# A change to a kernel

A Trainium2 kernel in Tile. Each change is traced through the code before it is run; then its result is given, and at the end why.

## The inputs

From the reference program:

~~~python
D_MODEL = 1024
BATCH = 1
SEQ = 1024
DEPTH = 1
N_META = 16
D_MIX = D_MODEL
EPS = 1e-6
DIFF_HEADS = 4
DIFF_QK_DIM = 64
DIFF_V_DIM = 2 * DIFF_QK_DIM
DIFF_WIDTH = DIFF_HEADS * DIFF_V_DIM
ATTN_BLOCK = 128
REL_BUCKETS = 32
REL_MAX_DIST = 128
HGRN_HEADS = 4
HGRN_EXPAND = 128
HGRN_WIDTH = D_MIX - DIFF_WIDTH
HGRN_HEAD_V = HGRN_WIDTH // HGRN_HEADS
HGRN_KDIM = HGRN_HEADS * HGRN_EXPAND
HGRN_CHUNK = 16
COL_SIZES = [DIFF_HEADS * 2 * DIFF_QK_DIM,
             DIFF_HEADS * 2 * DIFF_QK_DIM,
             DIFF_WIDTH,
             HGRN_KDIM,
             HGRN_KDIM,
             HGRN_WIDTH,
             HGRN_WIDTH]
IN_COLS = sum(COL_SIZES)
SPLITS = [int(s) for s in np.cumsum(COL_SIZES)[:-1]]
D_FF = 2816
CONV_WIDTH = 3
kernel_name = "hymba_diffattn_hgrn2_convffn_layer"
_drawn_inputs = setup_inputs
def setup_inputs(seed: int = 0) -> dict:
    key = jax.random.key(seed)
    ks = jax.random.split(key, 17)
    f32 = jnp.float32
    def nrm(k, shape, s):
        return jax.random.normal(k, shape, f32) * s
    def gain(k, shape):
        return 1.0 + 0.02 * jax.random.normal(k, shape, f32)
    return {
        "x": nrm(ks[0], (BATCH, SEQ, D_MODEL), 1.0),
        "meta_tokens": nrm(ks[1], (N_META, D_MODEL), 1.0),
        "rel_bias_table": nrm(ks[2], (REL_BUCKETS, DIFF_HEADS), 0.5),
        "hgrn_lb_logits": nrm(ks[3], (DEPTH + 1, HGRN_KDIM), 0.1),
        "ln_mix_pre": gain(ks[4], (DEPTH, D_MODEL)),
        "ln_mix_post": gain(ks[5], (DEPTH, D_MODEL)),
        "w_in": nrm(ks[6], (DEPTH, D_MODEL, IN_COLS), D_MODEL ** -0.5),
        "diff_lambda": nrm(ks[7], (DEPTH, 4, DIFF_QK_DIM), 0.1),
        "diff_subln": gain(ks[8], (DEPTH, DIFF_V_DIM)),
        "hgrn_gnorm": gain(ks[9], (DEPTH, HGRN_HEAD_V)),
        "w_out": nrm(ks[10], (DEPTH, D_MIX, D_MODEL), D_MIX ** -0.5),
        "ln_ffn_pre": gain(ks[11], (DEPTH, D_MODEL)),
        "ln_ffn_post": gain(ks[12], (DEPTH, D_MODEL)),
        "w_ffn_up": nrm(ks[13], (DEPTH, D_MODEL, 2 * D_FF), D_MODEL ** -0.5),
        "ffn_conv_w": nrm(ks[14], (DEPTH, CONV_WIDTH, 2 * D_FF), CONV_WIDTH ** -0.5),
        "ffn_conv_b": nrm(ks[15], (DEPTH, 2 * D_FF), 0.01),
        "w_ffn_down": nrm(ks[16], (DEPTH, D_FF, D_MODEL), D_FF ** -0.5),
    }
def setup_inputs(seed=0):
    import zlib
    import numpy as np
    out = dict(_drawn_inputs(seed))
    spreads = {}
    factors = {'ln_mix_post': 3.299,
     'diff_subln': 4.154,
     'hgrn_gnorm': 5.17,
     'ln_ffn_pre': 3.39,
     'ln_ffn_post': 4.999,
     'ffn_conv_b': 6.939}
    for name, (base, spread) in spreads.items():
        noise = np.random.default_rng([zlib.crc32(name.encode()), seed]).standard_normal(out[name].shape)
        drawn = base * np.exp(spread * noise) if base else spread * noise
        out[name] = __import__('jax').numpy.asarray(drawn.astype(out[name].dtype))
    for name, factor in factors.items():
        out[name] = (out[name] * factor).astype(out[name].dtype)
    return out
~~~

## The kernel

This version passes the check below. Parts that the changes do not touch are left out, as marked.

~~~python
import math
from contextlib import ExitStack, nullcontext
import concourse.bass as bass
import concourse.tile as tile
from concourse import mybir
from concourse._compat import with_exitstack
from concourse.masks import make_identity
F32 = mybir.dt.float32
F32R = mybir.dt.float32r
U8 = mybir.dt.uint8
AF = mybir.ActivationFunctionType
ALU = mybir.AluOpType
AX = mybir.AxisListType
PSUM = bass.MemoryType.PSUM
P = 128
META = 16
SEQ = 1024
L = META + SEQ
D = 1024
KD = D // P
DFF = 2816
NF = DFF // P
HEADS = 4
NBLK = 9
EPS = 1e-6
BIG = 9.0e18
NEG = -3.0e38
GROUPS = [(0, 3), (3, 6), (6, 9)]
WN = [258, 256]
C0 = [0, 514]
FA, FH, FO = 840, 800, 740
def start(i):
    return 0 if i == 0 else META + P * (i - 1)
def rows(i):
    return META if i == 0 else P
class Ordered:
    def __init__(self, tc, engine, state):
        self.tc, self.engine, self.state = tc, engine, state
    def __getattr__(self, name):
        call = getattr(self.engine, name)
        def issue(*args, **kw):
            ins = call(*args, **kw)
            return self.tc.keep_in_program_order(ins) if self.state["ordered"] else ins
        return issue
def interleave(dense, sides, fill, lead=0):
    sides = list(sides)
    live = True
    def feed(budget):
        nonlocal live
        while live and budget > 0:
            c = next(dense, False)
            if c is False:
                live = False
            elif c is None:
                return
            else:
                budget -= c
    feed(lead)
    while sides:
        for s in list(sides):
            c = next(s, False)
            if c is False:
                sides.remove(s)
                continue
            feed(fill * (c or 1))
    feed(1e12)
@with_exitstack
def layer_kernel(ctx: ExitStack, tc: tile.TileContext, x, meta, table, lbl, gpre, gpost, win,
                 lamv, subln, gnorm, wout, gfpre, gfpost, wup, cw, cb, wdown, onehot, masks, out):
    nc = tc.nc
    state = {"ordered": False}
    V, A = Ordered(tc, nc.vector, state), Ordered(tc, nc.scalar, state)
    G = Ordered(tc, nc.gpsimd, state)
    T, SY = nc.tensor, nc.sync
    def pool(name, bufs, side="left", space=None):
        kw = {"side": side} if space is None else {"space": space}
        cm = tc.tile_pool(name=name, bufs=bufs, reuse_waits="tile", **kw)
        return cm, cm.__enter__()
    def close(*cms):
        for cm in cms:
            cm.__exit__(None, None, None)
# ... lines 82 to 88 left out
    def const(shape, name, dt=F32):
        return cp.tile(shape, dt, tag=name, name=name)
# ... lines 91 to 101 left out
    nlam = const([P, 1], "nlam")
    cwt = const([P, 2 * NF, 3], "cwt")
    cbt = const([P, 2 * NF], "cbt")
    m0 = const([P, 2, KD, 2], "m0", F32R)
    hsc = dp.tile([SEQ, D], F32, tag="hsc", name="hsc")
    gsc = dp.tile([DFF, SEQ], F32, tag="gsc", name="gsc")
    tsc = dp.tile([4, DFF // 2, 512], F32, tag="tsc", name="tsc")
    msc = dp.tile([NBLK, P, 2, KD * P], F32, tag="msc", name="msc")
    rsc = dp.tile([HEADS, P * 384], F32, tag="rsc", name="rsc")
    def ps_in(name):
        return pp.tile([P, 512], F32, tag="ip", name=name, bufs=deep["ip"])
    def ps_m(name):
        return pp.tile([P, 512], F32, tag="m", name=name, bufs=deep["m"])
    def ps_s(name):
        return pp.tile([P, 2, 512], F32, tag="S", name=name)
    def split(hi, lo, raw, eng=None, after=None):
        A.copy(hi, raw)
        with nullcontext() if after is None else tc.issue_after(after.ins):
            (eng or G).tensor_tensor(lo, raw, hi.bitcast(F32), op=ALU.subtract)
    def load_split(src, name, where=None, bufs=4):
        raw = wp.tile([P, 512], F32, tag="wr", name=f"wr_{name}", bufs=3)
        hi = (where or wp).tile([P, 512], F32R, tag="wh", name=f"wh_{name}", bufs=bufs)
        lo = (where or wp).tile([P, 512], F32R, tag="wl", name=f"wl_{name}", bufs=bufs)
        last_load.append(SY.dma_start(raw, src))
        split(hi, lo, raw)
        return hi, lo
    def rstd_of(dst, ss, n):
        A.activation(dst, ss, AF.Ln, bias=eps[: dst.shape[0]], scale=1.0 / n)
        A.activation(dst, dst, AF.Exp, scale=-0.5)
    mx_cm, mxp = pool("mix", 1)
    def long_tile(name):
        return mxp.tile([P, 8, WN[0]], F32, tag="X0", name=name).rearrange("p a c -> p (a c)")
    def parts_tile(name):
        return mxp.tile([P, 2, 384], F32R, tag="ms", name=f"ms{name}", bufs=2)
    def parts_store(k, b0, b1, m, off):
        n = b1 - b0
        for l in range(2):
            SY.dma_start(msc[b0:b1, :, l, P * k:P * k + P].rearrange("b p c -> p b c"),
                         m[:, l, off:off + P * n].bitcast(F32).rearrange("p (b c) -> p b c", c=P))
    ws_cm, wsp = pool("wdsums", 6)
    at_cm, atp = pool("at", 1)
    ahi = atp.tile([P, KD, L], F32R, tag="ahi", name="ahi")
    alo = atp.tile([P, KD, L], F32R, tag="alo", name="alo")
    last_load = []
    def down_sums():
        def load(k):
            with tc.issue_after(last_load[-1].ins):
                for nm, kk, half in (("11", k, 0), ("12", k, 1), ("22", k + NF // 2, 1), ("21", k + NF // 2, 0)):
                    b[nm] = wsp.tile([P, 512], F32, tag="wd", name=f"wd{nm}_{k}")
                    SY.dma_start(b[nm], wdown[P * kk: P * (kk + 1), 512 * half: 512 * (half + 1)])
        b = {}
        load(0)
        yield
        yield
        for k in range(NF // 2):
            for j, d, p_, q_ in ((0, "11", "12", "11"), (2, "12", "22", "12"), (1, "22", "22", "11"), (3, "21", "21", "22")):
                V.tensor_tensor(b[d], b[p_], b[q_], op=ALU.subtract)
                with tc.issue_after(last_load[-1].ins):
                    SY.dma_start(tsc[j][P * k: P * (k + 1)], b[d])
                yield
            if k + 1 < NF // 2:
                load(k + 1)
                yield
    wd_sums = down_sums()
    at_p_cm, ap_ = pool("attn", 1, "right")
    z_cm, zp = pool("pre", 2, "right")
    def load_m(m, name, where=None, bufs=4):
        return [load_split(win[m][:, 512 * c: 512 * (c + 1)], f"{name}_{c}", where, bufs) for c in range(2)]
    def proj_group(g, parts, name, evac):
        b0, b1 = GROUPS[g]
        t0, t1 = start(b0), start(b1 - 1) + P
        n = t1 - t0
        pt = ps_in(f"pi_{name}_{g}")
        for k in range(KD):
            yield from proj_step(pt[:, :n], parts, k, t0, t1, lambda: evac(g, b0, b1, t0, t1, pt[:, :n]))
    def proj_step(pt, parts, k, t0, t1, evac):
        cost = max(115.0, 0.42 * (t1 - t0))
        hi, lo = parts[k // 4]
        s = slice(P * (k % 4), P * (k % 4 + 1))
        T.matmul(pt, hi[:, s], ahi[:, k, t0:t1], start=(k == 0), stop=False)
        yield cost
        T.matmul(pt, hi[:, s], alo[:, k, t0:t1], start=False, stop=False)
        yield cost
        T.matmul(pt, lo[:, s], ahi[:, k, t0:t1], start=False, stop=(k == KD - 1))
        if k == KD - 1:
            evac()
        yield cost
    gb = zp.tile([P, D], F32, tag="gb", name="gb", bufs=1)
    ones = zp.tile([P, 384], F32, tag="rb", name="ones", bufs=1)[:1, :P]
    G.memset(ones, 1.0)
    xts, xss = {}, {}
    def spare_tile(tag):
        return mxp.tile([P, 8, WN[0]], F32, tag=tag, name=f"{tag}_in").rearrange("p a c -> p (a c)")
    def load_x(i, where=None):
        xts[i] = zp.tile([P, D], F32, tag="xt", name=f"xt{i}", bufs=3) if where is None else where
        SY.dma_start(xts[i][: rows(i)], meta if i == 0 else x[P * (i - 1): P * i, :])
    def pre_stat(i):
        r = rows(i)
        xss[i] = zp.tile([P, D], F32, tag="xs", name=f"xs{i}", bufs=3)
        ss = zp.tile([P, 1], F32, tag="ss", name=f"ss{i}", bufs=3)
        A.activation(xss[i][:r], xts[i][:r], AF.Square, accum_out=ss[:r])
        rstd_of(ss[:r], ss[:r], D)
        return ss
    def pre_scale(i, half, ss):
        r = rows(i)
        cs = slice(512 * half, 512 * half + 512)
        V.scalar_tensor_tensor(xss[i][:r, cs], xts[i][:r, cs], ss[:r], gb[:r, cs], ALU.mult, ALU.mult)
    def pre_turn(i, half, pt):
        r = rows(i)
        for j in range(4):
            k = 4 * half + j
            T.transpose(pt[:, j * r:(j + 1) * r], xss[i][:r, P * k: P * (k + 1)], ident[:r, :r])
        pv = pt[:, : 4 * r].rearrange("p (k t) -> p k t", k=4)
        return pv, slice(4 * half, 4 * half + 4), slice(start(i), start(i) + r)
    def pre_hi(pv, ks, s):
        return A.copy(ahi[:, ks, s], pv)
    def pre_lo(pv, ks, s):
        return V.tensor_tensor(alo[:, ks, s], pv, ahi[:, ks, s].bitcast(F32), op=ALU.subtract)
    def pre_block(i):
        with tc.issue_after(last_hi.ins):
            ss = pre_stat(i)
        for half in range(2):
            pre_scale(i, half, ss)
        outs = [pre_turn(i, half, ps_m(f"px{i}_{half}")) for half in range(2)]
        for out_ in outs:
            pre_hi(*out_)
        for out_ in outs:
            pre_lo(*out_)
        yield
    def smalls():
        lg = zp.tile([P, 2, HEADS], F32, tag="lg", name="lg", bufs=1)
# ... lines 233 to 238 left out
        lmx = zp.tile([P, HEADS], F32, tag="lmx", name="lmx", bufs=1)
        V.tensor_tensor(lmx, lg[:, 0], lg[:, 1], op=ALU.max)
        for l in range(2):
            V.tensor_tensor(lg[:, l], lg[:, l], lmx, op=ALU.subtract)
        A.activation(lg, lg, AF.Exp)
        V.tensor_tensor(lmx, lg[:, 0], lg[:, 1], op=ALU.add)
# ... lines 245 to 248 left out
    def bias_tables():
        lv = zp.tile([P, 4, 64], F32, tag="lv", name="lv", bufs=1)
        SY.dma_start(lv, lamv.to_broadcast([P, 256]))
        le = zp.tile([P, 2], F32, tag="le", name="le", bufs=1)
# ... lines 253 to 255 left out
        A.activation(le, le, AF.Exp)
        V.tensor_tensor(nlam, le[:, 1:2], le[:, 0:1], op=ALU.subtract)
        V.tensor_scalar(nlam, nlam, -(0.8 - 0.6 * math.exp(0.0)), None, ALU.add)
        oh = zp.tile([32, 384], F32, tag="oh", name="oh", bufs=1)
        SY.dma_start(oh, onehot)
        tb = zp.tile([32, HEADS], F32, tag="tb", name="tb", bufs=1)
        SY.dma_start(tb, table)
        tbb = zp.tile([32, HEADS, P], F32, tag="tbb", name="tbb", bufs=1)
        V.tensor_copy(tbb, tb.rearrange("b (h o) -> b h o", o=1).to_broadcast([32, HEADS, P]))
        for h in range(HEADS):
            pt = ps_m(f"pb{h}")
            T.matmul(pt[:, :384], tbb[:, h], oh, start=True, stop=True)
            rb = zp.tile([P, 384], F32, tag="rb", name=f"rb{h}", bufs=1)
            V.tensor_copy(rb, pt[:, :384])
            V.tensor_scalar(rb[:, :256], rb[:, :256], rb[:, 0:1], None, ALU.subtract)
            G.memset(rb[:, 256:], NEG)
            SY.dma_start(rsc[h].rearrange("(p c) -> p c", p=P), rb)
            yield
    def to_nat(dst, srcT, b0, b1, name):
        pt = ps_m(f"pn_{name}")
        j0 = max(b0, 1)
        off = start(j0) - start(b0)
        n = b1 - j0
        if b0 == 0:
            T.transpose(pt[:, 256:384], srcT[:, :P], ident)
        for j in range(n):
            T.transpose(pt[:, P * j: P * (j + 1)], srcT[:, off + P * j: off + P * (j + 1)], ident)
        if b0 == 0:
            A.copy(dst[:META, 0], pt[:META, 256:384])
        A.copy(dst[:, j0:b1], pt[:, : P * n].rearrange("p (j c) -> p j c", c=P))
    def sigmoid(dst, e, src):
        A.activation(e, src, AF.Exp, scale=-1.0)
        V.tensor_scalar(e, e, BIG, None, ALU.min)
        A.activation(e, e, AF.Ln, bias=one)
        A.activation(dst, e, AF.Exp, scale=-1.0)
    late = []
    carry = []
    halved = [None]
    def carried():
        tails = list(carry)
        carry.clear()
        return tails
    def hgrn_in(h):
        t = {
            "f": hp.tile([P, L], F32, tag="f", name=f"f{h}"),
            "kr": hp.tile([P, L], F32, tag="kr", name=f"kr{h}"),
            "vn": hp.tile([P, NBLK, P], F32, tag="vn", name=f"vn{h}"),
            "q": long_tile(f"hq{h}")[:, :L],
            "h": h,
        }
        G.memset(t["vn"][:, 0], 0.0)
        def ev_f(g, b0, b1, t0, t1, pt):
            fs = t["f"][:, t0:t1]
            sigmoid(fs, t["kr"][:, t0:t1], pt)
            A.activation(t["kr"][:, t0:t1], fs, AF.Identity, bias=omlb[:, h:h + 1], scale=nomlb[:, h:h + 1])
            A.activation(fs, fs, AF.Identity, bias=lb[:, h:h + 1], scale=omlb[:, h:h + 1])
        def ev_q(g, b0, b1, t0, t1, pt):
            A.mul(t["q"][:, t0:t1], pt, 128 ** -0.5)
        def ev_i(g, b0, b1, t0, t1, pt):
            ht = hp.tile([P, 384], F32, tag="ht", name=f"ht{h}_{g}", bufs=3)
            A.copy(ht[:, : t1 - t0], pt)
            late.append((t["vn"], ht, b0, b1, f"vh{h}_{g}"))
        def ev_g(g, b0, b1, t0, t1, pt):
            if g == 0:
                t["gate"] = hp.tile([P, L], F32, tag="gate", name=f"gate{h}")
            s = hp.tile([P, 384], F32, tag="sg", name=f"sg{h}_{g}")[:, : t1 - t0]
            sigmoid(s, s, pt)
            V.tensor_tensor(t["gate"][:, t0:t1], pt, s, op=ALU.mult)
        return t, [(16 + h, f"hf{h}", ev_f), (12 + h, f"hq{h}", ev_q), (20 + h, f"hi{h}", ev_i), (24 + h, f"hg{h}", ev_g)]
    def flush():
        while late:
            to_nat(*late.pop(0))
    def hgrn_head(t, done=None):
        h, f, kr, vn = t["h"], t["f"], t["kr"], t["vn"]
        big = range(1, NBLK)
        t1 = hp.tile([P, L // 2], F32, tag="tt", name=f"tt{h}")
        t2 = hp.tile([P, 384], F32, tag="ht", name=f"t2{h}", bufs=3)[:, : L // 4]
        tree = [f, t1, t2]
        a32 = hp.tile([P, 384], F32, tag="sg", name=f"a32{h}")[:, :256].rearrange("p (n c) -> p n c", n=8)
        def q(t0, t1_):
            return t["q"][:, t0:t1_]
        def halve(src, dst):
            pr = src.rearrange("p (b two) -> p b two", two=2)
            halved[0] = G.tensor_tensor(dst, pr[:, :, 0], pr[:, :, 1], op=ALU.mult)
        halve(f, t1)
        halve(t1, t2)
        def diag():
            pt = ps_m(f"pd{h}")
            for b in big:
                for g in range(4):
                    r0 = start(b) + 32 * g
                    T.matmul(pt[32 * g:32 * g + 32, 32 * (b - 1):32 * b], kr[:, r0:r0 + 32], q(r0, r0 + 32), start=True, stop=True)
            T.matmul(pt[:META, 256:272], kr[:, :META], q(0, META), start=True, stop=True)
            V.tensor_tensor(q(0, L), q(0, L), f, op=ALU.mult)
            V.tensor_tensor(a32, pt[:, :256].rearrange("p (n c) -> p n c", n=8),
                            ident32.rearrange("p (o c) -> p o c", o=1).to_broadcast([P, 8, 32]), op=ALU.mult)
            V.tensor_tensor(am[:META, 8, :META], pt[:META, 256:272], ident32[:META, :META], op=ALU.mult)
# ... lines 353 to 410 left out
        def chain(g):
# ... lines 412 to 414 left out
            kn = hp.tile([P, 3, P], F32, tag="ht", name=f"kn{nm}", bufs=3)
# ... lines 416 to 424 left out
            for c in range(nn):
                b = b0 + c
                ns = hp.tile([P, P], F32, tag="st", name=f"st{nm}_{c}", bufs=5)
# ... lines 428 to 461 left out
    def norm_tiles(nm):
        return (hp.tile([P, 3, P], F32, tag="on", name=f"on{nm}", bufs=2),
                hp.tile([P, 8], F32, tag="nss", name=f"nss{nm}", bufs=2))
    def normed(k, b0, src, on, ss, C, n, gain, nm, raw=None, gate=None):
# ... lines 466 to 474 left out
        W = start(b0 + n - 1) + rows(b0 + n - 1) - start(b0)
# ... lines 476 to 483 left out
        def halves(hi, lo, cols):
            A.copy(hi, raw[:, cols])
            V.tensor_tensor(lo, raw[:, cols], hi.bitcast(F32), op=ALU.subtract)
# ... lines 487 to 495 left out
    kl = [ap_.tile([P, L], F32R, tag=f"kl{m}", name=f"kl{m}") for m in range(2)]
    for m in range(2):
        G.memset(kl[m][64 * (1 - m): 64 * (2 - m)].bitcast(F32), 0.0)
    az = [ap_.tile([P, P], F32, tag=f"az{m}", name=f"az{m}") for m in range(2)]
    for m in range(2):
        G.memset(az[m], 0.0)
    def attn_in(h):
        qs = [ap_.tile([P, L], F32R, tag=f"q{m}", name=f"q{m}_{h}") for m in range(2)]
        ks = [ap_.tile([P, L], F32R, tag=f"k{m}", name=f"k{m}_{h}") for m in range(2)]
        vn = ap_.tile([P, NBLK, P], F32, tag="avn", name=f"avn{h}")
        G.memset(vn[:, 0], 0.0)
        rr = ap_.tile([P, 256], F32, tag="rr", name=f"rr{h}")
        own = [slice(0, 64), slice(64, 128)]
        oth = [slice(64, 128), slice(0, 64)]
        def ev_q(g, b0, b1, t0, t1, pt):
            for m in range(2):
                A.mul(qs[m][own[m], t0:t1], pt[own[m]], 0.125)
                V.scalar_tensor_tensor(qs[m][oth[m], t0:t1], pt[own[m]], 0.125, qs[m][own[m], t0:t1].bitcast(F32), ALU.mult, ALU.subtract)
        def ev_k(g, b0, b1, t0, t1, pt):
            for m in range(2):
                A.copy(ks[m][own[m], t0:t1], pt[own[m]])
                V.tensor_tensor(kl[m][own[m], t0:t1], pt[own[m]], ks[m][own[m], t0:t1].bitcast(F32), op=ALU.subtract)
                A.copy(ks[m][oth[m], t0:t1], pt[own[m]])
        def ev_v(g, b0, b1, t0, t1, pt):
            vt = ap_.tile([P, 384], F32, tag="vt", name=f"vt{h}_{g}", bufs=1)
            A.copy(vt[:, : t1 - t0], pt)
            late.append((vn, vt, b0, b1, f"va{h}_{g}"))
        return (qs, ks, vn, rr), [(h, f"dq{h}", ev_q), (4 + h, f"dk{h}", ev_k), (8 + h, f"dv{h}", ev_v)]
    def attn(h, tens):
# ... lines 525 to 527 left out
        def scores(i):
            r = rows(i)
            q0 = start(i)
            W = q0 + r
            nm = f"{h}_{i}"
            pb = ap_.tile([P, 2, L], F32, tag="pb", name=f"pb{nm}", bufs=2)
            st = ap_.tile([P, 12], F32, tag="st", name=f"ast{nm}", bufs=3)
# ... lines 535 to 537 left out
            def qk_mm(dst, m, c0, n):
                T.matmul(dst, qs[m][:, q0:q0 + P], ks[m][:, c0:c0 + n], start=True, stop=False)
                T.matmul(dst, qs[m][:, q0:q0 + P], kl[m][:, c0:c0 + n], start=False, stop=True)
            nmx, sm, rc = st[:r, 0:2], st[:r, 2:4], st[:r, 4:5]
            if W <= 512:
                S = ps_s(f"S{nm}")
# ... lines 544 to 550 left out
            else:
                for m in range(2):
                    S = ps_s(f"S{nm}_{m}")
                    hw = (W if W <= 912 else 528) // 2
                    for p_ in range(2):
                        qk_mm(S[:, p_, :hw], m, p_ * hw, hw)
                    mx = nmx[:, m:m + 1]
                    if W <= 912:
# ... lines 559 to 562 left out
                    else:
                        E = ps_m(f"E{nm}_{m}")
# ... lines 565 to 580 left out
        def values(i):
            r = rows(i)
            q0 = start(i)
            W = q0 + r
            nm = f"{h}_{i}"
            pb = pend.pop(i)
            pieces = [list(range(j, min(j + 4, i + 1))) for j in range(0, i + 1, 4)]
            ats = []
            for pi, blks in enumerate(pieces):
                pt = ps_m(f"pt{nm}_{pi}")
                at = ap_.tile([P, len(blks) if pi == 2 else 4, P], F32, tag=f"at{pi // 2}", name=f"at{nm}_{pi}", bufs=2 - pi // 2)
                for jj, j in enumerate(blks):
                    b = rows(j) if i == 0 else P
                    T.transpose(pt[:b, jj * r:(jj + 1) * r], pb[:r, 0, start(j):start(j) + b], ident[:r, :r])
                pv = pt.rearrange("p (j q) -> p j q", j=4)[:, :, :r] if r == P else None
                n0 = len(blks)
                if pi == 0:
                    A.copy(az[i % 2][:META, :r], pt[:META, :r])
                lo = 1 if pi == 0 else 0
                if n0 > lo:
                    (A.copy if pi % 2 else V.tensor_copy)(at[:, lo:n0], pv[:, lo:n0])
                ats.append(at)
                yield 0.8 if i < 4 else 0.6
            pend["ats"] = ats, pieces
        def apply(i):
            r = rows(i)
            q0 = start(i)
            W = q0 + r
            nm = f"{h}_{i}"
            ats, pieces = pend.pop("ats")
            if "tail" in pend and i != 1:
                yield from pend.pop("tail")
            po = ps_m(f"pa{nm}")
# ... lines 614 to 625 left out
            if i == 0 or i % 3 == 2:
                n = i - i0 + 1
                tail = normed(h, i0, on[:r, :n], on, ss, r, n, sub8, f"a{nm}")
                next(tail)
                pend["tail"] = tail
        yield from scores(0)
# ... lines 632 to 634 left out
        for i in range(NBLK):
            if i + 2 < NBLK:
                ahead = scores(i + 2)
                yield next(ahead)
            yield from apply(i)
            if i + 2 < NBLK:
# ... lines 641 to 643 left out
            if i + 1 < NBLK:
                yield from values(i + 1)
        carry.append(pend.pop("tail"))
    def dense(tiles, preload=None, side=iter(())):
        parts = preload
        for idx, (m, name, evac) in enumerate(tiles):
            if parts is None:
                parts = load_m(m, name)
            nxt = load_m(tiles[idx + 1][0], tiles[idx + 1][1]) if idx + 1 < len(tiles) else None
            for g in range(3):
                next(side, None)
                for step, c in enumerate(proj_group(g, parts, name, evac)):
                    if step == 8:
                        flush()
                    yield c
            parts = nxt
    t_a, tiles = attn_in(0)
    grow = zp.tile([P, D], F32, tag="xt", name="grow", bufs=3)[:1]
    SY.dma_start(grow, gpre)
# ... lines 663 to 666 left out
    def raw_tile(j, c):
        if 2 * j + c < 3 or (j, c) == (1, 0):
            return wp.tile([P, 512], F32, tag="wr", name=f"wr_{tiles[j][1]}_{c}", bufs=3)
        n = 2 * j + c - 3
        return spare[0][:, 512 * n: 512 * (n + 1)]
    raws, parts = {}, [[None, None] for _ in range(3)]
    def load_raw(j, c):
        raws[j, c] = raw_tile(j, c)
        SY.dma_start(raws[j, c], win[tiles[j][0]][:, 512 * c: 512 * (c + 1)])
    for c in range(2):
        for j in range(2):
# ... lines 678 to 683 left out
    def weights(j, c):
        hi = wp.tile([P, 512], F32R, tag="wh", name=f"wh_{tiles[j][1]}_{c}", bufs=4)
        lo = wp.tile([P, 512], F32R, tag="wl", name=f"wl_{tiles[j][1]}_{c}", bufs=4)
        (G.tensor_copy if j else A.copy)(hi, raws[j, c])
        G.tensor_tensor(lo, raws[j, c], hi.bitcast(F32), op=ALU.subtract)
        parts[j][c] = hi, lo
    state["ordered"] = True
# ... lines 691 to 693 left out
    for half in range(2):
# ... lines 695 to 705 left out
    def turn(i, half):
        turned[i, half] = pre_turn(i, half, banks0[i][half])
    for i in (1, 2):
        for half in range(2):
            pre_scale(i, half, stat[i])
    pre_scale(0, 1, stat[0])
    for i, half in ((0, 0), (1, 0), (1, 1), (2, 0), (2, 1), (0, 1)):
# ... lines 713 to 729 left out
    for half in range(2):
        pre_scale(3, half, stat[3])
    third = [ap_.tile([P, 4, 512], F32R, tag="pb", name=f"w3{c}", bufs=2) for c in range(2)]
    def far_block(i):
        ss = pre_stat(i)
        A.mul(xss[i], xts[i], ss)
        for half in range(2):
            cs = slice(512 * half, 512 * half + 512)
            G.tensor_tensor(xss[i][:, cs], xss[i][:, cs], gb[:, cs], op=ALU.mult)
# ... lines 739 to 741 left out
    def head0_first():
        g0 = GROUPS[0]
        t0, t1 = start(g0[0]), start(g0[1] - 1) + P
        n = t1 - t0
        pts = [ps_in(f"pi_{tiles[j][1]}_0")[:, :n] for j in range(2)]
        def part(j, half, w, a, first=False, last=False):
            for k in range(4 * half, 4 * half + 4):
                T.matmul(pts[j], parts[j][half][w][:, P * (k % 4): P * (k % 4 + 1)], a[:, k, t0:t1],
                         start=(first and k == 0), stop=(last and k == KD - 1))
                if last and k == KD - 1:
                    tiles[j][2](0, *g0, t0, t1, pts[j])
                yield 115
        yield from part(0, 0, 0, ahi, True)
# ... lines 755 to 773 left out
    def ahead_of(n):
        for _ in range(n):
            next(first_group)
    def block(i):
        outs = [pre_turn(i, half, ps_m(f"px{i}_{half}")) for half in range(2)]
        his = [pre_hi(*out_) for out_ in outs]
        los = [pre_lo(*out_) for out_ in outs]
        return his[-1], los[-1]
# ... lines 782 to 785 left out
    for c in range(2):
        G.tensor_tensor(third[c][:, 1], raws[2, c], third[c][:, 0].bitcast(F32), op=ALU.subtract)
        parts[2][c] = third[c][:, 0], third[c][:, 1]
    ahead_of(16)
# ... lines 790 to 794 left out
    def head0(g):
        for j, (m, name, evac) in enumerate(tiles):
            for step, c in enumerate(proj_group(g, parts[j], name, evac)):
                if step == 8:
                    flush()
                yield c
    def pre_blocks(bs):
        for i in bs:
            yield from pre_block(i)
    interleave(head0(1), [pre_blocks([6, 7, 8])], 3600, 1800)
    with tc.issue_after(last_lo.ins):
        smalls()
    interleave(head0(2), [bias_tables()], 2600)
    close(z_cm, p_cm)
    p_cm, pp = pool("ps", 2, space=PSUM)
    deep.update(ip=2, m=2)
    h_cm, hp = pool("hgrn", 1, "right")
    mask = hp.tile([P, 5, 16], U8, tag="mask", name="mask")
    SY.dma_start(mask, masks)
    ident32 = hp.tile([P, 32], F32, tag="ident32", name="ident32")
    V.tensor_reduce(ident32, ident.rearrange("p (g j) -> p j g", g=4), axis=AX.X, op=ALU.add)
    am = hp.tile([P, NBLK, P], F32, tag="am", name="am")
    G.memset(am, 0.0)
    for h in range(HEADS):
        t_h, tiles_h = hgrn_in(h)
        interleave(dense(tiles_h, None, wd_sums), [attn(h, t_a)] + carried(), FA, 1500)
        if h < HEADS - 1:
            t_a, tiles_a = attn_in(h + 1)
            interleave(dense(tiles_a, None, wd_sums), [hgrn_head(t_h)] + carried(), FH, 1500)
    close(at_cm)
    wo_cm, wop = pool("wo", 7)
    y_cm, yp = pool("y0", 1)
    ml_cm, mlp = pool("mixload", 1)
    y0 = yp.tile([P, NBLK, 512], F32, tag="y0", name="y0")
    ssy = yp.tile([P, NBLK, 4], F32, tag="ssy", name="ssy")
    gpo0 = yp.tile([P, 512], F32, tag="gpo0", name="gpo0")
    def load_wo(n):
        res = []
        for k in range(KD):
            raw = wp.tile([P, 512], F32, tag="wr", name=f"wor{n}_{k}", bufs=3)
            last_load.append(SY.dma_start(raw, wout[P * k: P * (k + 1), 512 * n: 512 * (n + 1)]))
            if n == 0 and k < 2:
                hi = wp.tile([P, 512], F32R, tag="wh", name=f"woh{n}_{k}", bufs=4)
                lo = wp.tile([P, 512], F32R, tag="wl", name=f"wol{n}_{k}", bufs=4)
            elif k < 5 if n == 0 else k > 5:
                hi, lo = (wsp.tile([P, 512], F32R, tag="wd", name=f"wo{x}{n}_{k}") for x in "hl")
            else:
                hi = wop.tile([P, 512], F32R, tag="woh", name=f"woh{n}_{k}")
                lo = wop.tile([P, 512], F32R, tag="wol", name=f"wol{n}_{k}")
            if k % 2 or (n == 0 and k):
                split(hi, lo, raw, V)
            else:
# ... lines 847 to 849 left out
    def tok(i):
        return (2, 14) if i == 0 else (P, start(i))
    def out_part(m, py, wo, ks, first, last):
        r = m.shape[-1]
        for k in ks:
            hi, lo = wo[k]
            mh, ml = m[:, 0, k], m[:, 1, k]
            T.matmul(py[:r], mh, hi, start=(first and k == ks[0]), stop=False)
            yield 216
            T.matmul(py[:r], mh, lo, start=False, stop=False)
            yield 216
            T.matmul(py[:r], ml, hi, start=False, stop=(last and k == ks[-1]))
            yield 216
    SLOTS = (("X1", "X2", "mp", "X1", "X2", "mp", "X1", "X2"), ("mp", "X1", "X2", "mp", "X1", "X2", "X1", "mp"))
    def block_tile(n, i):
        tag = SLOTS[n][i - 1]
        if tag == "mp":
            return mlp.tile([P, 2, KD, P], F32R, tag="mp", name=f"mp{n}_{i}")
        t = mxp.tile([P, 8, WN[0]], F32R, tag=tag, name=f"mp{n}_{i}")
        return t.rearrange("p a c -> p (a c)")[:, : 2 * KD * P].rearrange("p (l k t) -> p l k t", l=2, k=KD)
    def block_load(m, i, k0, k1):
        SY.dma_start(m[:, :, k0:k1].bitcast(F32).rearrange("p l k t -> p l (k t)"), msc[i][:, :, P * k0:P * k1])
    def first_load(i):
        blocks[i] = block_tile(0, i)
        block_load(blocks[i], i, 0, 4)
        block_load(blocks[i], i, 4, 7)
    def second_load(i):
        blocks[i] = block_tile(1, i)
        block_load(blocks[i], i, 0, 4)
        block_load(blocks[i], i, 4, 7 if i == 1 else 8)
# ... lines 880 to 882 left out
    wo0 = load_wo(0)
    wo0_loaded = last_load[-1]
    SY.dma_start(gpo0, gpost[:, :512].to_broadcast([P, 512]))
    def y0_gain(p):
        r = tok(p)[0]
        return G.tensor_tensor(y0[:r, p], y0[:r, p], gpo0[:r], op=ALU.mult)
    def out_last(p):
        r = tok(p)[0]
        py = ps_in(f"pz{p}")
        m = m0[:, :, KD - 1:] if p == 0 else k7(p)
        for _ in out_part(m, py, wo0[KD - 1:], range(1), True, True):
            pass
        V.tensor_tensor(y0[:r, p], y0[:r, p], py[:r], op=ALU.add)
        junk = qp.tile([P, 512], F32, tag="junk", name=f"jz{p}", bufs=1)
        A.activation(junk[:r], y0[:r, p], AF.Square, accum_out=ssy[:r, p, 0:1])
        A.activation(ssy[:r, p, 0:1], ssy[:r, p, 0:1], AF.Identity, bias=eps[:r], scale=1.0 / D)
        if p < 3:
            y0_gain(p)
    def out_first():
        pys = {}
        steps = [(1, 0), (2, 0), (1, 1), (2, 1), (1, 2), (2, 2)] + [(i, c) for i in range(3, NBLK) for c in range(3)]
        KS = (range(0, 2), range(2, 4), range(4, 7))
        for i, c in steps:
# ... lines 906 to 912 left out
            if c == 2:
                A.copy(y0[:, i], pys.pop(i))
            if i == 4 and c == 2:
                py = ps_in("py0_0")
                yield from out_part(m0, py, wo0, range(7), True, True)
                A.copy(y0[:2, 0], py[:2])
    interleave(out_first(), [hgrn_head(t_h, set())] + carried(), FO, 4200)
    close(h_cm, at_p_cm)
    sw_cm, swp = pool("sums", 1, "right")
# ... lines 922 to 924 left out
    for p in (1, 0):
        a_cm, a2p = pool(f"a2_{p}", 1, "right")
        a_cms.append(a_cm)
        at2.append(a2p.tile([P, KD, 2 * WN[p]], F32, tag=f"at2_{p}", name=f"at2_{p}"))
# ... lines 929 to 931 left out
    def load_raw4(ft):
        raws.clear()
        for nm, m, c in (("11", ft, 0), ("22", ft + NF, 1), ("21", ft + NF, 0), ("12", ft, 1)):
            raws[nm] = swp.tile([P, 512], F32, tag="ra", name=f"ra{ft}_{nm}", bufs=5)
            with tc.issue_after(wo0_loaded.ins):
                SY.dma_start(raws[nm], wup[m][:, 512 * c: 512 * (c + 1)])
    def w_sum(nm, a, b, op):
        sums[nm] = wp.tile([P, 512], F32, tag="wr", name=f"ws{nm}", bufs=3)
        G.tensor_tensor(sums[nm], a, b, op=op)
        return sums[nm]
    def prep(q):
        ft, j = divmod(q, 7)
        if ft >= NF or q in made:
            return
        if j == 0:
            load_raw4(ft)
            src = raws["11"]
            w_sum("1", raws["21"], raws["22"], ALU.add)
        elif j == 1:
            src = w_sum("2", sums["1"], raws["11"], ALU.subtract)
        elif j == 2:
            src = sums["1"]
        elif j == 3:
            src = w_sum("3", raws["11"], raws["21"], ALU.subtract)
        elif j == 4:
            src = raws["12"]
        elif j == 5:
            src = raws["22"]
        else:
            src = w_sum("4", raws["12"], sums["2"], ALU.subtract)
        where = swp if q % 2 else wp
        hi = where.tile([P, 512], F32R, tag="wh", name=f"uh{q}", bufs=4)
        lo = where.tile([P, 512], F32R, tag="wl", name=f"ul{q}", bufs=4)
        split(hi, lo, src, G if j % 2 == 0 and j else V)
        made[q] = (hi, lo)
    plain = {}
    def prep_plain():
        load_raw4(0)
        for j, nm in enumerate(("11", "12", "21", "22")):
            where = swp if j % 2 else wp
            hi = where.tile([P, 512], F32R, tag="wh", name=f"uh{nm}", bufs=4)
            lo = where.tile([P, 512], F32R, tag="wl", name=f"ul{nm}", bufs=4)
            split(hi, lo, raws[nm], G, halved[0])
            plain[nm] = (hi, lo)
    prep_plain()
    wo = load_wo(1)
    m7 = ep.tile([P, 8, 2, P], F32R, tag="e1", name="m7")
    for i in range(1, NBLK):
        SY.dma_start(m7[:, i - 1].bitcast(F32), msc[i][:, :, P * (KD - 1):])
    gpo = qp.tile([P, 512], F32, tag="gpo", name="gpo", bufs=1)
    SY.dma_start(gpo, gpost[:, 512:].to_broadcast([P, 512]))
    gfb = qp.tile([P, D], F32, tag="gfb", name="gfb", bufs=1)
    SY.dma_start(gfb, gfpre.to_broadcast([P, D]))
    a2t = {}
    def post(i, py):
        r, t0 = tok(i)
        xh = qp.tile([P, D], F32, tag="xh", name=f"xh{i}")
# ... lines 989 to 993 left out
        else:
            a2 = bp.tile([P, D], F32, tag="a2", name=f"a2_{i}", bufs=1)
        tmp = qp.tile([P, 512], F32, tag="tmp", name=f"tmp{i}", bufs=1)
        junk = qp.tile([P, 512], F32, tag="junk", name=f"junk{i}", bufs=1)
# ... lines 998 to 1018 left out
        for half in range(2):
# ... lines 1020 to 1031 left out
    def t_tiles(p, j, where, tag):
        if len(tag) == 1:
            both = where.tile([P, 8, WN[p]], F32R, tag=tag[0], name=f"t{p}_{j}")
            return both[:, 0:4], both[:, 4:8]
        both = where.tile([P, 8, int(tag[1])], F32R, tag=tag[0], name=f"t{p}_{j}")
        return both[:, 0:4, : WN[p]], both[:, 4:8, : WN[p]]
    def t_split(p, j, src, where, *tag):
        hi, lo = t_tiles(p, j, where, tag)
        A.copy(hi, src)
        V.tensor_tensor(lo, src, hi.bitcast(F32), op=ALU.subtract)
        tt[p][j] = (hi, lo)
    def quarter(p, j):
        n = WN[p]
        a, c = {0: (0, 0), 7: (0, n), 4: (4, 0), 6: (4, n)}[j]
        return at2[p][:, a:a + 4, c:c + n]
    def t_sums(p, where, last):
        b11, b12, b21, b22 = (quarter(p, j) for j in (0, 7, 4, 6))
        V.tensor_tensor(b11, b12, b11, op=ALU.subtract)
        V.tensor_tensor(b12, b22, b12, op=ALU.subtract)
        V.tensor_tensor(b22, b22, b11, op=ALU.subtract)
        t_split(p, 1, b22, where, f"t{p}_1")
        t_split(p, 2, b11, where, f"t{p}_2")
        t_split(p, 3, b12, where, f"t{p}_3")
        V.tensor_tensor(b21, b21, b22, op=ALU.subtract)
        t_split(p, 5, b21, *last)
    def run(*args):
        for _ in out_part(*args):
            pass
    def k7(i):
        return m7[:, i - 1:i].rearrange("p b l t -> p l b t")
    for i in range(1, NBLK):
        py = ps_s(f"py1_{i}")[:, 0]
# ... lines 1064 to 1100 left out
    def outputs(ft, p):
        return [xup.tile([P, 2 * WN[0]], F32, tag=t, name=f"{t}{ft}_{p}") for t in ("ug", "uu")]
    def conv(ft, p, side, u):
        m = ft + NF * side
        w = 2 * WN[p] - 2
        c = cv.tile([P, 514], F32, tag=f"c{side}", name=f"c{side}_{ft}_{p}", bufs=2 if side else 3)[:, :w]
        A.activation(c, u[:, 2:2 + w], AF.Identity, bias=cbt[:, m:m + 1], scale=cwt[:, m, 2:3])
        V.scalar_tensor_tensor(c, u[:, 1:1 + w], cwt[:, m, 1:2], c, ALU.mult, ALU.add)
        V.scalar_tensor_tensor(c, u[:, 0:w], cwt[:, m, 0:1], c, ALU.mult, ALU.add)
        return c
    def gated(ft, p, ug, uu):
        cg = conv(ft, p, 0, ug)
        A.activation(cg, cg, AF.Gelu_apprx_tanh)
        cu = conv(ft, p, 1, uu)
        G.tensor_tensor(cg, cg, cu, op=ALU.mult)
        SY.dma_start(gsc[P * ft: P * (ft + 1), C0[p]:C0[p] + 2 * WN[p] - 2], cg)
    def plain_unit(p, bank):
        n = WN[p]
        us = outputs(0, p)
        for col in range(2):
            for side in range(2):
                pt = bank(f"pq{p}_{col}{side}")[:, :n]
                for kh in range(2):
                    hi, lo = plain[f"{side + 1}{kh + 1}"]
                    th, tl = tt[p][(0, 4, 7, 6)[2 * col + kh]]
                    for k in range(4):
                        s = slice(P * k, P * (k + 1))
                        T.matmul(pt, hi[:, s], th[:, k], start=(kh + k == 0), stop=False)
                        T.matmul(pt, hi[:, s], tl[:, k], start=False, stop=False)
                        T.matmul(pt, lo[:, s], th[:, k], start=False, stop=(kh == 1 and k == 3))
                A.copy(us[side][:, col * n:(col + 1) * n], pt)
                yield
        gated(0, p, *us)
        yield
    def unit(ft, p, bank):
        n = WN[p]
        nm = f"{ft}_{p}"
        ug, uu = outputs(ft, p)
        x1, u2, u3 = (xup.tile([P, WN[0]], F32, tag=t, name=f"{t}_{nm}")[:, :n] for t in ("x1", "u2", "u3"))
        def mm(j, pt, first):
            hi, lo = made[7 * ft + j]
            th, tl = tt[p][j]
            for k in range(4):
                s = slice(P * k, P * (k + 1))
                T.matmul(pt, hi[:, s], th[:, k], start=(first and k == 0), stop=False, skip_group_check=True)
                T.matmul(pt, hi[:, s], tl[:, k], start=False, stop=False, skip_group_check=True)
                T.matmul(pt, lo[:, s], th[:, k], start=False, stop=(k == 3), skip_group_check=True)
        pa = bank(f"pa{nm}")[:, :n]
        mm(0, pa, True)
        A.copy(x1, pa)
        yield
        pb = bank(f"pb{nm}")[:, :n]
        mm(1, pb, True)
        marks[ft, p] = V.tensor_tensor(u2, pb, x1, op=ALU.add)
        yield
        pc = bank(f"pc{nm}")[:, :n]
        mm(2, pc, True)
        yield
        mm(3, pb, False)
        V.tensor_tensor(u3, pb, x1, op=ALU.add)
        V.tensor_tensor(uu[:, n:2 * n], pc, u3, op=ALU.add)
        yield
        mm(4, pa, False)
        A.copy(ug[:, :n], pa)
        yield
        mm(5, pb, False)
        V.tensor_tensor(uu[:, :n], pb, x1, op=ALU.add)
        yield
        mm(6, pc, False)
        V.tensor_tensor(ug[:, n:2 * n], pc, u2, op=ALU.add)
        gated(ft, p, ug, uu)
        yield
    free = [ps_in("pq0"), ps_in("pq1")]
    both = ps_s("pq2")
    free += [both[:, 0], both[:, 1]]
    p0 = plain_unit(0, lambda nm: free.pop(0))
    next(p0)
    trans(7)
    t_split(1, 0, quarter(1, 0), tp, "t1_0")
    t_split(1, 4, quarter(1, 4), tp, "t1_4")
    for _ in range(3):
        next(p0)
    trans(8)
    t_split(1, 7, quarter(1, 7), tp, "t1_5")
# ... lines 1185 to 1188 left out
    def ps_b(name):
        return p3.tile([P, 512], F32, tag="b", name=name)
    t2_cm, t2p = pool("tsplit2", 1)
    p1 = plain_unit(1, ps_b)
    for j in range(4):
        prep(7 + j)
        next(p1)
    t_sums(1, t2p, (tp, "t1_5"))
    close(a_cms.pop(), b_cm)
    v_cm, cv = pool("conv", 2, "right")
    dn_cm, dn = pool("down", 4, "right")
    next(p0)
    for j in range(4, 7):
        prep(7 + j)
    for ft in range(1, NF):
        units = [unit(ft, p, ps_b) for p in range(2)]
        for j in range(7):
            prep(7 * (ft + 1) + j)
            for u in units:
                next(u)
            if (ft, j) == (1, 1):
                with tc.issue_after(marks[1, 1].ins):
                    next(p1)
    close(t2_cm, t_cm, xu_cm, mx_cm)
    f_cm, fp = pool("fin", 1)
    NH, TAIL = NF // 2, 3
    ORDER = (1, 2, 5, 6, 3, 7, 4)
    keep = {nm: fp.tile([P, NH, 512], F32, tag=nm, name=nm) for nm in ("ga", "gb", "gc", "gs")}
    c11 = fp.tile([P, 4, 512], F32, tag="c11", name="c11")
    x5 = fp.tile([P, 4, 512], F32, tag="x5", name="x5")
    gfo = fp.tile([P, D], F32, tag="gfo", name="gfo")
    ssd = fp.tile([P, 8, 2], F32, tag="ssd", name="ssd")
    x1 = ep.tile([P, 4, 512], F32, tag="e0", name="x1")
    u2 = ep.tile([P, 4, 512], F32, tag="e1", name="u2")
    SY.dma_start(gfo, gfpost.to_broadcast([P, D]))
    def g_src(k, half):
        return gsc[P * k: P * (k + 1), 512 * half: 512 * (half + 1)]
    def g_in(k, half, nm):
        t = dn.tile([P, 512], F32, tag="gk", name=f"gi{nm}_{k}")
        SY.dma_start(t, g_src(k, half))
        return t
    def w_in(pr, k):
        t = swp.tile([P, 512], F32, tag="ra", name=f"wi{pr}_{k}", bufs=5)
        if pr in (5, 6, 7, 4):
            SY.dma_start(t, tsc[(5, 6, 7, 4).index(pr)][P * k: P * (k + 1)])
        else:
            kk, half = {1: (k, 0), 2: (k + NH, 0), 3: (k + NH, 1)}[pr]
            SY.dma_start(t, wdown[P * kk: P * (kk + 1), 512 * half: 512 * (half + 1)])
        return t
    def sums5(k):
        SY.dma_start(keep["gc"][:, k], g_src(k, 1))
        b = g_in(k + NH, 1, "5")
        V.tensor_tensor(keep["gs"][:, k], keep["gc"][:, k], b, op=ALU.add)
        SY.dma_start(keep["ga"][:, k], g_src(k, 0))
    def operands(pr, k):
# ... lines 1244 to 1251 left out
        elif pr == 6:
            V.tensor_tensor(gs, gs, ga, op=ALU.subtract)
            a = gs
        elif pr == 3:
            V.tensor_tensor(gb, gb, gs, op=ALU.subtract)
            a = gb
        elif pr == 7:
            V.tensor_tensor(ga, ga, gc, op=ALU.subtract)
            a = ga
        else:
            a = g_in(k + NH, 1, "4")
        b = w_in(pr, k)
        nm = f"{pr}_{k}"
        gh = dn.tile([P, 512], F32R, tag="gh", name=f"gh{nm}")
        gl = dn.tile([P, 512], F32R, tag="gl", name=f"gl{nm}")
        split(gh, gl, a, V)
        wh = wp.tile([P, 512], F32R, tag="wh", name=f"wh{nm}", bufs=4)
        wl = wp.tile([P, 512], F32R, tag="wl", name=f"wl{nm}", bufs=4)
# ... lines 1270 to 1276 left out
    def ahead(i):
        if i < len(steps):
            with tc.high_priority() if i == 0 else nullcontext():
                ready[i] = operands(*steps[i])
        for k in early.get(i, []):
            sums5(k)
    banks = {}
    def mms(i, m):
        pr, k = steps[i]
        gh, gl, wh, wl = ready[i]
        s = slice(P * m, P * (m + 1))
        py = banks[pr][m]
        T.matmul(py, gh[:, s], wh, start=(k == 0 and pr not in (3, 7)), stop=False, skip_group_check=True)
        T.matmul(py, gh[:, s], wl, start=False, stop=False, skip_group_check=True)
        T.matmul(py, gl[:, s], wh, start=False, stop=(k == NH - 1), skip_group_check=True)
    hhs = {}
    def squares(src, m, c):
        sq = fp.tile([P, 512], F32, tag="sq", name=f"sq{m}_{c}")
        A.activation(sq, src, AF.Square, accum_out=ssd[:, m, c:c + 1])
    def rstd(m, c):
        s_ = ssd[:, m, c:c + 1]
        A.activation(s_, s_, AF.Ln, bias=ssd[:, m, 1 - c:2 - c], scale=1.0 / D)
        A.activation(s_, s_, AF.Exp, scale=-0.5)
        return s_
    def as_bias(m, c):
        s_ = ssd[:, m, c:c + 1]
        A.activation(s_, s_, AF.Identity, bias=eps, scale=1.0 / D)
    def evac(pr, m, py):
# ... lines 1305 to 1315 left out
        elif pr == 3:
# ... lines 1317 to 1320 left out
            hh = fp.tile([P, D], F32, tag="hh", name=f"hh{m}", bufs=2)
# ... lines 1322 to 1347 left out
    LOOK = 3
    for i in range(LOOK):
        ahead(i)
    for i, (pr, k) in enumerate(steps):
        ahead(i + LOOK)
        if k == 0:
# ... lines 1354 to 1356 left out
            if pr == 4:
                hh4 = fp.tile([P, 4, D], F32, tag="gs", name="hh4")
# ... lines 1359 to 1372 left out
_NAMES = ["x", "meta", "table", "lbl", "gpre", "gpost", "win", "lamv", "subln", "gnorm", "wout",
# ... lines 1374 to 1376 left out
    def c(a):
        return np.ascontiguousarray(a)
# ... lines 1379 to 1412 left out
def kernel(**inputs):
# ... lines 1414 to 1419 left out
    for name in _NAMES:
        a = arrays[name]
        feed[f"in_{name}_dram"] = a
        args.append(nc.dram_tensor(f"in_{name}_dram", a.shape, mybir.dt.from_np(a.dtype), kind="ExternalInput").ap())
    args.append(nc.dram_tensor("out_0_dram", (SEQ, D), F32, kind="ExternalOutput").ap())
# ... lines 1425 to 1429 left out
~~~

## The check

Each version is built for the chip and then run in the instruction-level simulator with its race detector on. The run must end, and the outputs must be finite and agree with the reference within bounds. A version can fail by a data race, a semaphore race, a deadlock, NaN or inf, wrong values, a read of memory that it has not written, or a refusal by the build. The simulator fills memory that was never written with NaN and refuses most reads of bytes that still belong to an earlier tile. Tile gives a tile its slot at its first write; tiles of one tag take their slots in the order in which the code first writes them, while other ready work may be reordered; a deadlock over slots is found when the kernel is built. The race detector takes semaphore waits and drains, with what follows from them, as order. Queue order serves between TensorE's matmuls and transposes, except in the row-tile case below; on another engine it does not order a compute instruction's write after an earlier compute instruction's read, whatever the distance. It also counts as data races, when nothing orders them, two engines on one PSUM bank and 32-partition quadrant, reads included; two matmuls from different row tiles of one tiling mode into one bank and quadrant; and two Pool instructions in which different Q7 cores both read or both write the same 16 partitions, the cores being counted from each operand's start partition. A wait on an engine's compute instruction covers its earlier compute instructions. Most reads of SBUF or PSUM bytes last written under another tensor's name are refused, padding included.

## Change 1, to the kernel above

~~~diff
--- before.py
+++ after.py
@@ -143,26 +143,6 @@
     ahi = atp.tile([P, KD, L], F32R, tag="ahi", name="ahi")
     alo = atp.tile([P, KD, L], F32R, tag="alo", name="alo")
     last_load = []
-    def down_sums():
-        def load(k):
-            with tc.issue_after(last_load[-1].ins):
-                for nm, kk, half in (("11", k, 0), ("12", k, 1), ("22", k + NF // 2, 1), ("21", k + NF // 2, 0)):
-                    b[nm] = wsp.tile([P, 512], F32, tag="wd", name=f"wd{nm}_{k}")
-                    SY.dma_start(b[nm], wdown[P * kk: P * (kk + 1), 512 * half: 512 * (half + 1)])
-        b = {}
-        load(0)
-        yield
-        yield
-        for k in range(NF // 2):
-            for j, d, p_, q_ in ((0, "11", "12", "11"), (2, "12", "22", "12"), (1, "22", "22", "11"), (3, "21", "21", "22")):
-                V.tensor_tensor(b[d], b[p_], b[q_], op=ALU.subtract)
-                with tc.issue_after(last_load[-1].ins):
-                    SY.dma_start(tsc[j][P * k: P * (k + 1)], b[d])
-                yield
-            if k + 1 < NF // 2:
-                load(k + 1)
-                yield
-    wd_sums = down_sums()
     at_p_cm, ap_ = pool("attn", 1, "right")
     z_cm, zp = pool("pre", 2, "right")
     def load_m(m, name, where=None, bufs=4):
@@ -644,14 +624,13 @@
             if i + 1 < NBLK:
                 yield from values(i + 1)
         carry.append(pend.pop("tail"))
-    def dense(tiles, preload=None, side=iter(())):
+    def dense(tiles, preload=None):
         parts = preload
         for idx, (m, name, evac) in enumerate(tiles):
             if parts is None:
                 parts = load_m(m, name)
             nxt = load_m(tiles[idx + 1][0], tiles[idx + 1][1]) if idx + 1 < len(tiles) else None
             for g in range(3):
-                next(side, None)
                 for step, c in enumerate(proj_group(g, parts, name, evac)):
                     if step == 8:
                         flush()
@@ -817,10 +796,10 @@
     G.memset(am, 0.0)
     for h in range(HEADS):
         t_h, tiles_h = hgrn_in(h)
-        interleave(dense(tiles_h, None, wd_sums), [attn(h, t_a)] + carried(), FA, 1500)
+        interleave(dense(tiles_h), [attn(h, t_a)] + carried(), FA, 1500)
         if h < HEADS - 1:
             t_a, tiles_a = attn_in(h + 1)
-            interleave(dense(tiles_a, None, wd_sums), [hgrn_head(t_h)] + carried(), FH, 1500)
+            interleave(dense(tiles_a), [hgrn_head(t_h)] + carried(), FH, 1500)
     close(at_cm)
     wo_cm, wop = pool("wo", 7)
     y_cm, yp = pool("y0", 1)
@@ -1200,12 +1179,29 @@
     next(p0)
     for j in range(4, 7):
         prep(7 + j)
+    def down_sums(k):
+        b = {}
+        for nm, kk, half in (("11", k, 0), ("12", k, 1), ("22", k + NF // 2, 1), ("21", k + NF // 2, 0)):
+            b[nm] = dn.tile([P, 512], F32, tag="gk", name=f"wd{nm}_{k}")
+            SY.dma_start(b[nm], wdown[P * kk: P * (kk + 1), 512 * half: 512 * (half + 1)])
+        yield
+        for j, d, p_, q_ in ((0, "11", "12", "11"), (2, "12", "22", "12"), (1, "22", "22", "11"), (3, "21", "21", "22")):
+            V.tensor_tensor(b[d], b[p_], b[q_], op=ALU.subtract)
+            SY.dma_start(tsc[j][P * k: P * (k + 1)], b[d])
+            yield
+    def all_sums():
+        for k in range(NF // 2):
+            yield from down_sums(k)
+            yield
+    wd_sums = all_sums()
     for ft in range(1, NF):
         units = [unit(ft, p, ps_b) for p in range(2)]
         for j in range(7):
             prep(7 * (ft + 1) + j)
             for u in units:
                 next(u)
+            if ft > 1 and j in (1, 3, 5):
+                next(wd_sums, None)
             if (ft, j) == (1, 1):
                 with tc.issue_after(marks[1, 1].ins):
                     next(p1)
~~~

### Trace

1. The diff, hunk by hunk.
 - Hunk 1 removes the old `down_sums` and its `wd_sums`. It used `wsp` tag `wd` (6 slots), four `[P, 512]` tiles per k, and stored to `tsc`.
 - Hunk 2 removes the `side` argument of `dense` and its `next(side, None)`.
 - Hunk 3 removes `wd_sums` from the two `dense` calls in the head loop.
 - Hunk 4 adds `down_sums(k)` and `all_sums()` after `prep(7 + j)`. The tiles are now `dn` tag `gk` (4 slots). The feed-forward loop steps the generator under `if ft > 1 and j in (1, 3, 5)`.

2. Hunk 1, what goes with the old block. Each load and store there sat in `tc.issue_after(last_load[-1].ins)`, which only set an order on the SY queue. `last_load` itself stays and `wo0_loaded = last_load[-1]` still finds entries from `load_split` and `load_wo`. Tag `wd` stays in use in `load_wo`, for `wo{x}{n}_{k}`. Could those tiles have leaned on an earlier write of the slot? Their hi and lo halves are full `[P, 512]` tiles; the printed branch `split(hi, lo, raw, V)` writes both in full before the matmuls. The other branch is left out and the change does not touch it. This closes.

3. Hunks 2 and 3. The second positional parameter `preload` keeps its default None, so `dense(tiles_h)` means what `dense(tiles_h, None, ...)` meant. Does any printed call still pass `side`? Both callers are in the head loop, and both are edited. This closes.

4. Hunk 4, operands. `b[d]` and its inputs are F32 SBUF `[P, 512]` tiles at partition 0, so both inputs of the Vector subtraction start in one quadrant. `tsc[j][P*k:P*(k+1)]` is 128 rows by 512 of a `[4, 1408, 512]` tile, so k=10 would end exactly at row 1408. Loads read `wdown` rows for kk up to 21, ending at 2816 = DFF. All are within bounds.

5. Arithmetic order: 11 = 12-11, 12 = 22-12, 22 = 22-11, 21 = 21-22. The tuple list is character for character the old one, with the same j. The third line reads the new 11 and the fourth the new 22, as before. Values agree for every k that runs.

6. Slots of `gk`. For k=0 four tiles fill four slots at the first step. For k=1 the first load needs a slot that a k=0 tile frees, for example that of `wd11_0`, whose last users are its store and the `22` subtraction. Could this cycle? Those users come from nexts 2 to 4 and depend only on their loads, never on a k=1 tile; the `21` slot frees after the store of next 5. Later `g_in` tiles take the same tag after them in code order. No cycle follows, and Tile places the release waits, including the ones from the store DMAs.

7. Space. `dn` is opened before the loop with 4 buffers, and `gk` already holds `[P, 512]` F32 tiles from `g_in`. The tag gains no size and no new slots. `close(t2_cm, t_cm, xu_cm, mx_cm)` does not close `dn`, so the tiles stay valid. This closes without a sum.

8. How many times is the generator stepped? NF = 2816/128 = 22, so `for ft in range(1, NF)` gives ft = 1..21. `ft > 1` leaves 2..21, which is 20 values. With j in (1, 3, 5) there are 3 steps each, so 60 calls of `next(wd_sums, None)`.

9. How many steps does the work need? By hand for k=0:
 - next 1: four loads, first `yield`.
 - next 2: subtraction and store of `tsc[0]`.
 - next 3: store of `tsc[2]`.
 - next 4: store of `tsc[1]`.
 - next 5: store of `tsc[3]`.
 - next 6: `down_sums(0)` ends and `all_sums` reaches its own `yield`.
 - next 7: loads for k=1.
 So each k costs 6 and k begins at next 6k+1. A middle trip, k=5, takes nexts 31 to 36. k=9 takes 55 to 60. k=10 would load at next 61 and store at 62, 63, 64 and 65.

10. With 60 calls the last one, at (ft, j) = (21, 5), stops at the outer `yield` after k=9. Nothing for k=10 is emitted: `range(NF // 2)` has 11 values and only 10 run.

11. Is the remainder drained elsewhere? The line after the loop is `close(t2_cm, t_cm, xu_cm, mx_cm)`, followed by `pool("fin", 1)` and the allocations. No printed line there advances `wd_sums`. The old count needed no drain either: the heads gave 4·12 + 3·9 = 75 steps, while the old generator needed 2 + 11·5 - 1 = 56 yields and one finishing call. So no old drain is implied in the left-out lines, and the diff adds none.

12. Who reads the missing rows? `w_in(pr, k)` issues `SY.dma_start(t, tsc[(5, 6, 7, 4).index(pr)][P * k: P * (k + 1)])` for pr 5, 6, 7, 4. The `steps` list is left out, but `keep` has NH = 11 slots per tensor and `stop=(k == NH - 1)` closes each group at k = 10. Hence k=10 is among the steps. For pr=5, k=10 the DMA reads `tsc[0][1280:1408]`, 128 x 512 floats.

13. Does anything else write those bytes? `tsc` is a DRAM tile from `dp`; its only printed writer is the store in `down_sums`, with k ≤ 9 now reaching row 1279. Rows 1280 to 1407 of all four planes are never written. They hold the simulator's NaN fill. The read comes first, in the copy into the `ra` tile.

14. Ordering for the rows that are written: Tile tracks the `tsc` store and its later load as accesses of one tile. The Trainium skill's page on DMA says a DMA that reads what an earlier one wrote must wait for the first one's completion semaphore; Tile emits that wait. No race is found for k ≤ 9.

15. Weighing. Slots, space, arithmetic and ordering close. The short step count is certain on every schedule, being fixed when the Python loops unroll: 60 calls against 65 needed. The forecast is a read of never-written DRAM rows by the `w_in` load at k=10. The nearest alternative is that the same fault is reported as NaN downstream.

Verdict before the run: it reads memory that it has not written, or goes out of bounds (chance of passing: 3 in 100).

### Result

The version produced NaN or inf.

~~~text
NonfiniteError: tsc_89 has 65536 nan elements, 100%
~~~

## Trying a fix

Steps 8 to 13 found this fault: 60 calls, 65 needed. The 65536 NaN elements of `tsc_89` match one unwritten 128 x 512 block at k=10. The repair must fit all eleven trips; dropping the idle outer `yield` does so without leaving the loop.

~~~diff
--- before.py
+++ after.py
@@ -1193,5 +1193,4 @@
         for k in range(NF // 2):
             yield from down_sums(k)
-            yield
     wd_sums = all_sums()
     for ft in range(1, NF):
~~~

Each k now costs five calls, so k=10 loads at call 51 and stores its last plane at call 55, inside the 60. No tile or slot is added. The new risk is that the next four loads follow one call after the last store; Tile still makes each wait for its slot's old users, which need no later tile. A second fault behind the NaN read remains possible but unlikely. Chance of passing: 90 in 100.

The patched version passed the check.

The pass confirms the cause: with five calls per k, the 60 calls reach the stores of k = 10, which end at call 55. The patch cures the fault and keeps the sums in the feed-forward loop. It gives up only the idle call between two k. Draining `wd_sums` after the loop would be another place to mend. The patched version was not run on a chip.

## Why change 1 failed

A generator does only the work that its calls reach, and what lies past the last call is never emitted. That follows from the Python code, which fixes the count when the loops unroll; the NaN fill is the check's rule. Before the change the calls from `dense` outnumbered the yields, so all 11 blocks were written.

On a chip (not run) the missing stores are missing too, so the last product steps would use whatever the DRAM held and give wrong outputs.

The trace in hindsight. Steps 8 to 10 decided it, and their counts hold; step 12 tied k = 10 to a reader and step 13 found no other printed writer. Step 15 put a read of unwritten rows first and NaN second; they are one event, which the message reports as NaN in `tsc` itself. Step 12 inferred the step list from `stop=(k == NH - 1)` and `keep`, as `steps` is left out; the message agrees with it. The slot, space and ordering closures in steps 6, 7 and 14 are supported by the patched version, which keeps those lines and now runs them for k = 10 as well.

To carry over. When a loop advances a generator a fixed number of times, count the calls against the yields up to the last store, outer yields included, and look for a drain after the loop before trusting that every block a later reader needs is written.
